# A change to a kernel

A Trainium2 kernel in raw Bass. Each change is traced through the code before it is run; then its result is given, and at the end why.

## The inputs

From the reference program:

~~~python
D_MODEL = 1024
BATCH = 1
SEQ = 512
DEPTH = 2
N_MIXERS = 2
HEAD_DIM = 128
N_MAIN_HEADS = 12
N_MEM_HEADS = 4
N_MEM = 256
INNER = (N_MAIN_HEADS + N_MEM_HEADS) * HEAD_DIM
MAIN_W = N_MAIN_HEADS * HEAD_DIM
MEM_W = N_MEM_HEADS * HEAD_DIM
RET_KEY_DIM = HEAD_DIM // 2
BLOCK_Q = 128
RET_CHUNK = 128
ROPE_BASE = 10000.0
EPS = 1e-6
NEG = -1e30
FOX_IN = 3 * MAIN_W + N_MAIN_HEADS + MEM_W + INNER
RET_IN = 2 * N_MAIN_HEADS * RET_KEY_DIM + MAIN_W + MEM_W + INNER
N_FOX = len(range(0, DEPTH, N_MIXERS))
N_RET = len(range(1, DEPTH, N_MIXERS))
DEPTH_2 = 1
GRID_W = 64
CTX_LEN = 256
D_HYENA = 512
D_GLA = D_MODEL - D_HYENA
GLA_HEADS = 4
GLA_DK = D_GLA // 2
GLA_DV = D_GLA
GLA_HEAD_DK = GLA_DK // GLA_HEADS
GLA_HEAD_DV = GLA_DV // GLA_HEADS
GATE_RANK = 16
GATE_NORMALIZER = 16.0
GLA_CHUNK = 64
SHORT_CONV = 3
FILTER_EMB = 33
FILTER_BANDS = (FILTER_EMB - 1) // 2
FILTER_HIDDEN = 64
FAST_DECAY_PCT = 0.3
SLOW_DECAY_PCT = 1.5
DECAY_TARGET = 1e-2
D_FF = 4 * D_MODEL
def setup_inputs(seed=0):
    out = dict(first_inputs(seed))
    for name, value in second_inputs(seed + 1).items():
        if name != "x":
            out[name + "_2"] = value
    return out
def setup_inputs(seed=0):
    import zlib
    import numpy as np
    out = dict(_drawn_inputs(seed))
    spreads = {}
    factors = {'mem_norm_g': 8.0,
     'ctx_2': 3.322,
     'c_ctx_2': 4.573,
     'conv_b_2': 4.389,
     'gk_w_fwd_2': 3.048,
     'gk_b_fwd_2': 8.0,
     'gk_w_bwd_2': 4.036,
     'gk_b_bwd_2': 8.0,
     'gla_norm_2': 8.0,
     'norm_mlp_2': 3.795}
    for name, (base, spread) in spreads.items():
        noise = np.random.default_rng([zlib.crc32(name.encode()), seed]).standard_normal(out[name].shape)
        drawn = base * np.exp(spread * noise) if base else spread * noise
        out[name] = __import__('jax').numpy.asarray(drawn.astype(out[name].dtype))
    for name, factor in factors.items():
        out[name] = (out[name] * factor).astype(out[name].dtype)
    return out
~~~

## The kernel

This version passes the check below. Parts that the changes do not touch are left out, as marked.

~~~python
import math
from contextlib import ExitStack
import numpy as np
import concourse.bass as bass
from concourse import mybir
ALU = mybir.AluOpType
ACT = mybir.ActivationFunctionType
AX = mybir.AxisListType
F32 = mybir.dt.float32
F32R = mybir.dt.float32r
BF16 = mybir.dt.bfloat16
U32 = mybir.dt.uint32
KB = 1024
BASE = 16640
NRAW, NW = 5, 3
T = 512
MAGIC = 12582912.0
TWO_PI_HI = 6.28125
# ... lines 19 to 24 stand in the diff
for _n, _w in (("g0", 8), ("g1", 8), ("gm", 8), ("gf", 8), ("gmix", 8), ("gmlp", 8), ("gfin", 8),
               ("bada", 48), ("cw", 36), ("cb", 12), ("hb", 4), ("gn", 1), ("bf", 1), ("c", 8),
               ("cc", 8), ("fr", 1), ("fb", 3), ("nt", 4)):
    PAR[_n] = (_at, _w)
    _at += _w
NPAR = _at
OUT2 = tuple((n, kh) for kh in range(2) for n in range(4))
# ... lines 32 to 107 left out
        self.at, self.complete = {}, False
# ... lines 109 to 118 left out
    def also(self, *name):
        self.marks.at[name] = self, self.n
    def last(self):
        return self, self.n
class Engine:
    def __init__(self, eng):
        self.eng, self.seen = eng, {}
    def wait_ge(self, *marks):
        for m in marks:
            if m and self.seen.get(m[0], 0) < m[1]:
                self.seen[m[0]] = m[1]
                self.eng.wait_ge(m[0].sem, m[1])
class Tally:
    def wait_ge(self, *a):
        pass
    def then_inc(self, *a):
        pass
# ... lines 136 to 189 left out
def build(nc, a, out, stack):
    done = Marks()
# ... lines 192 to 196 left out
    def at(name, shape, kb, dt=F32, extra=0):
        return nc.alloc_sbuf_tensor_at(name, shape, dt, offset=BASE + int(kb * KB) + extra)
    by_pe, by_dve, by_act, by_pool = (signal(n) for n in ("tensor_done", "vector_done", "scalar_done", "gpsimd_done"))
# ... lines 200 to 209 left out
    bank = [psum[:, i, :] for i in range(8)]
# ... lines 211 to 221 left out
    onesr = at("ones", [128, 128], 164.5, F32R)
    ones = onesr[:, :].bitcast(F32)
    mask = at("mask", [128, 128], 165)
    par = at("par", [128, NPAR], 165.5)
    o1 = 165.5 * KB + 4 * ((NPAR + 7) // 8 * 8)
    small = {}
    for n, w in (("eps", 8), ("sc", 8), ("scc", 8), ("mod", 48), ("modc", 16), ("gx", 8), ("gxc", 8), ("gx2", 8), ("gfx", 8),
                 ("mx", 8), ("nmx", 8), ("sum", 8), ("rs", 8), ("cq", 48), ("tq", 16)):
        small[n] = at(n, [128, w], 0, F32, int(o1))
# ... lines 231 to 237 stand in the diff
    cq = small["cq"][:, :].rearrange("p (i h) -> p i h", i=4)
    ada_acc = [at("ada%d" % i, [128, 1024], o) for i, o in enumerate((140, 144, 201.5, 104))]
    C0 = 167.5
    T1, T2 = at("T1", [128, T], C0 + 30), at("T2", [128, T], C0 + 32)
    R = at("R", [128, T], C0 + 38)
    ACC = at("ACC", [128, T], C0 + 24)
    ACC2 = at("ACC2", [128, T], C0 + 22)
# ... lines 245 to 289 left out
    R2 = at("R2", [128, T], C0 + 20)
# ... lines 291 to 309 left out
    RH = [R, at("RH", [128, T], 84)]
# ... lines 311 to 348 left out
    EM_TURN = {("ends", 0, 0): 1, ("ends", 0, 1): 0, ("decays", 0, 0): 1, ("decays", 0, 1): 0,
               ("decays", 1, 0): 1, ("decays", 1, 1): 2, ("ends", 1, 0): 3, ("ends", 1, 1): 0}
    turns = {}
    def temp(*name):
        return (T1, T2)[turns[name] % 2]
    def temp_free(*name):
        return done("temp", turns[name] - 2) if turns[name] > 2 else None
    def tensor(pe):
        free = {i: () for i in range(8)}
        def mm(dst, w, x, start, stop):
            return pe.eng.matmul(dst, w, x, start=start, stop=stop, skip_group_check=True)
        def turn(dst, x):
            return pe.eng.transpose(dst, x, ident[:, :])
        def fold(acc, g, n, h):
            b = 6 + h
            pe.wait_ge(done("ada", g, n), *free[b])
            for j in range(4):
                i = turn(bank[b][:, 128 * j:128 * j + 128], ada_acc[acc][:, 512 * h + 128 * j:512 * h + 128 * j + 128])
# ... lines 367 to 372 left out
        def features(tag, xh, xl, kts, first, last, banks, u, hi=nothing, lo=nothing, by_k=False, hooks=None, kh=0, keep=False):
# ... lines 374 to 467 left out
        def scales(tag, acc, n):
            pe.wait_ge(done("squared", tag), done("ones"), *free[6])
            mm(bank[6][:, 0:n], ones[:, :], acc[:, 0:n], True, True).then_inc(*by_pe("sum", tag))
            free[6] = (done("sum kept", tag),)
            pe.wait_ge(*free[7])
            for t in range(n // 128):
                i = mm(bank[7][:, t:t + 1], acc[:, 128 * t:128 * t + 128], ones[:, 0:1], t == 0, t == n // 128 - 1)
# ... lines 475 to 509 left out
        def mem_turn(l, h):
            pe.wait_ge(done("m probs", l, h))
            for j in range(2):
                b = (4, 7)[j]
                pe.wait_ge(*free[b])
                for i in range(4):
                    e = turn(bank[b][:, 128 * i:128 * i + 128], S4[:, i, 128 * j:128 * j + 128])
                e.then_inc(*by_pe("m turned", l, h, j))
                free[b] = (done("m pt", l, h, j),)
        def mem_attend(l, h):
# ... lines 520 to 524 left out
            free[5] = (done("z used", l, 12 + h),)
# ... lines 526 to 533 left out
        mem_keys(0, 0, 2, lambda: scales("x0", ACC, T))
        mem_keys(0, 1, 3)
        scales("mem", ACC2, 256)
# ... lines 537 to 556 left out
        for i in range(4):
            e = turn(bank[6][:, 128 * i:128 * i + 128], CT[:, 128 * i:128 * i + 128])
        e.then_inc(*by_pe("gates turned"))
        free[6] = (done("cq"),)
# ... lines 561 to 576 left out
        def fox_turn(h):
            pe.wait_ge(done("f probs", h))
            for j in (0, 1, 3, 2):
                b, o = BK[j], 0 if j != 3 else 384
                pe.wait_ge(*free[b])
                for i in range(j, 4):
                    c = o + 128 * (i - j)
                    e = turn(bank[b][:, c:c + 128], Sc[:, OFF_S[i] + 128 * j:OFF_S[i] + 128 * j + 128])
# ... lines 585 to 587 left out
        def fox_attend(h):
# ... lines 589 to 602 left out
            free[5] = (done("z used", 0, h),)
# ... lines 604 to 633 left out
        unit_f(("qm", 2), (0, 1), *hi_lo("x1"), by_k=1, beside=lambda: scales("x1", ACC, T))
# ... lines 635 to 645 left out
        def ret_scores(p):
            def both(*at_once):
# ... lines 648 to 656 left out
            both((0, 0), (0, 1))
            both((1, 0), (1, 1))
            both((2, 0), (3, 1))
            free[PLACE[0][0]] = (done("r pt", 2 * p, 0),)
            free[PLACE[0][2]] = (done("r pt", 2 * p + 1, 0),)
            both((3, 0), (2, 1))
            for j, odd in ((1, 1), (3, 1), (1, 0), (3, 0), (2, 0), (2, 1)):
                free[PLACE[j][2 * odd]] = (done("r pt", 2 * p + odd, j),)
        def ret_attend(h):
# ... lines 666 to 679 left out
            free[b] = (done("z used", 1, h) if h < 11 else done("l", "o", 1, h),)
        def ret_sum(h):
            pe.wait_ge(done("r squared", h), done("ones"), *free[6])
# ... lines 683 to 705 left out
        def filter_norm():
            pe.wait_ge(done("energy", 3), *free[4])
            for c in range(4):
                i = mm(bank[4][:, c:c + 1], EN[:, 128 * c:128 * c + 128], ones[:, 0:1], c == 0, c == 3)
# ... lines 710 to 728 left out
                    mm(bank[b], FTH[:, k, cs, c], xh[:, k, :], k == k0, False)
                    mm(bank[b], FTH[:, k, cs, c], xl[:, k, :], False, False)
                pe.wait_ge(done("dft low"))
                for k in (k0, k0 + 1):
                    i = mm(bank[b], FTL[:, k, cs, c], xh[:, k, :], False, k == k0 + 1)
                i.then_inc(*by_pe("spectrum", tag, ft, n))
        pe.wait_ge(done("energy", 3), done("taps low", 3))
        phases("filter", (URH, URL), (USH, USL), 0, SP_BANKS[0], (0, 1))
# ... lines 737 to 743 stand in the diff
        phases("filter", (URH, URL), (USH, USL), 0, SP_BANKS[0], (2, 3))
        phases("filter", (URH, URL), (USH, USL), 1, SP_BANKS[1])
        for ft in range(2):
            for n in range(4):
                free[SP_BANKS[ft][n]] = (done("spectrum kept", ft, n),)
        pe.wait_ge(*free[4])
        for k in range(2):
            mm(bank[4][0:1, :], FTH[:, k, 1, 0:1], URH[:, k, :], k == 0, False)
            i = mm(bank[4][0:1, :], FTH[:, k, 1, 0:1], URL[:, k, :], False, k == 1)
        i.then_inc(*by_pe("even sum"))
        free[4] = (done("even sum kept"),)
        def turn_u(c):
            b = 2 + c
            pe.wait_ge(done("u", c), *free[b])
            for k in range(4):
                ut = UT[:, c, :].rearrange("p (n two) -> p two n", two=2)[:, k // 2, 128 * (k % 2):128 * (k % 2) + 128]
                i = turn(bank[b][:, 128 * k:128 * k + 128], ut)
# ... lines 761 to 765 left out
        unit_f(("hx1", 0), (2, 3), *hi_lo("x2"), by_k=2)
# ... lines 767 to 774 left out
        pe.wait_ge(done("squared", "ctx"), *free[4])
        mm(bank[4][:, 0:256], ones[:, :], ACC[:, 0:256], True, True).then_inc(*by_pe("sum", "ctx"))
        free[4] = (done("sum kept", "ctx"),)
# ... lines 778 to 801 left out
        def both_gates(d):
            for n, (b, src, t0) in enumerate(((2, GR, 0), (3, GR, 2), (7, GC, 0))):
                pe.wait_ge(done("bias row", n // 2), done("gk"), *free[b])
# ... lines 805 to 823 left out
        for j in range(2):
            b = 5 + j
            pe.wait_ge(done("kept", ("gk", 0), j), *free[b])
            for k in range(4):
                i = turn(bank[b][:, 128 * k:128 * k + 128], kT[:, j, 128 * k:128 * k + 128])
# ... lines 829 to 837 left out
        def gla_context(i):
            hc = slice(128 * i, 128 * i + 128)
            pe.wait_ge(done("lg", 1, 2), done("masks in"), *free[3])
            for d, seq in enumerate((((0, 4, 0), (0, None, 1), (1, 4, 1)), ((0, 5, 0), (1, 5, 1), (1, None, 0)))):
                for n, (t, mk, s) in enumerate(seq):
                    o = 256 * d + 128 * t
                    e = mm(bank[3][:, o:o + 128], MS[:, mk, :] if mk else ones[:, :], LC[:, d, s, hc], d == 0 and n == 0,
# ... lines 845 to 899 left out
        def gla_sum(i, banks):
            for h in range(2):
                k = 4 + 2 * i + h
                pe.wait_ge(done("g squared", i, h), *free[banks[h]])
# ... lines 904 to 931 left out
        def first_shift():
            pe.wait_ge(done("shift sums"), *free[7])
            for j in range(2):
                i = mm(bank[7][:, j:j + 1], WA[:, 128 * j:128 * j + 128], ones[:, 0:1], j == 0, j == 1)
# ... lines 936 to 950 left out
        def first_tiles():
            pe.wait_ge(done("squared", "x3"), *free[6])
            mm(bank[6], ones[:, :], ACC[:, :], True, False)
        def first_scale():
            pe.wait_ge(done("last square", "x3"))
            mm(bank[6], ones[:, :], temp("last", "x3")[:, :], False, True).then_inc(*by_pe("sum", "x3"))
            by_pe.also("temp", turns["last", "x3"])
# ... lines 958 to 1007 left out
        def turn_out(t, half):
            b = END_BANKS[half][t]
            pe.wait_ge(*free[b], *((done("sums read"),) if b == 6 else ()))
            for k in range(4 * half, 4 * half + 4):
                pe.wait_ge(done("weighted", k))
                i = turn(bank[b][:, 128 * (k % 4):128 * (k % 4) + 128], XG[:, k, 128 * t:128 * t + 128])
            i.then_inc(*by_pe("turned out", t, half))
        pe.wait_ge(*free[6])
        for src, mark, last in ((ACC, done("squared", "x5"), False), (temp("last", "x5"), None, True)):
            pe.wait_ge(mark)
            for t in range(4):
                if last:
                    pe.wait_ge(done("last square half", t // 2))
                i = mm(bank[6][:, t:t + 1], src[:, 128 * t:128 * t + 128], ones[:, 0:1], not last and t == 0, last and t == 3)
# ... lines 1022 to 1029 left out
    def vector(dve):
        eng = dve.eng
        tt, ts = eng.tensor_tensor, eng.tensor_scalar
        now = {"q read": None, "s read": None, "pt read": None, "nmx free": None, "z read": None, "v read": None}
        ada_last, ada_free, silu = {}, {}, []
        def stt(dst, x, s, y, op0, op1):
            return eng.scalar_tensor_tensor(out=dst, in0=x, scalar=s, in1=y, op0=op0, op1=op1)
        count = [0]
        def turn(*name):
            count[0] += 1
            turns[name] = count[0]
            return temp(*name)
        def temp_used(*name):
            by_dve.also("temp", turns[name])
# ... lines 1044 to 1064 left out
        def ada(i, g, k):
            for n, acc in enumerate(ada_targets(g)):
# ... lines 1067 to 1070 left out
                else:
                    dve.wait_ge(done("raw", i), ada_last[acc])
                    stt(ada_acc[acc][:, :], x, c[:, k:k + 1], ada_acc[acc][:, :], ALU.mult, ALU.add).then_inc(*by_dve())
# ... lines 1074 to 1087 left out
        def add_square(tag, k, n, first=False, last=False, acc=ACC, free=None):
            q = turn("square", tag, k)
# ... lines 1090 to 1097 left out
            if last:
                by_dve.also("squared", tag)
        def scaled_low(tag, k, src, g, xh, xl):
            dve.wait_ge(done("h", tag, k))
            stt(xl[:, k, :], src[:, k, :], g, xh[:, k, :].bitcast(F32), ALU.mult, ALU.subtract).then_inc(*by_dve("l", tag, k))
        def store_q(tag, j, scale, rx):
            dve.wait_ge(done("unit", tag, j), done("scale", rx), now["q read"])
            stt(Qt[:, j, :], bank[j], -QSCALE, scale[:, :], ALU.mult, ALU.mult).then_inc(*by_dve("q", tag, j))
            by_dve.also("kept", tag, j)
        def gate_in(tag, j, dst, scale, rx):
            t = turn("gate", tag, j)
# ... lines 1109 to 1111 left out
            stt(dst, t[:, :], 1.0, dst, ALU.add, ALU.mult).then_inc(*by_dve("gated", tag, j))
            temp_used("gate", tag, j)
        def gate_plain(tag, j, b, dst):
            t = turn("gate", tag, j)
            dve.wait_ge(done("tanh", tag, j), *wide)
            stt(dst, t[:, :], 1.0, bank[b], ALU.add, ALU.mult).then_inc(*by_dve("gated", tag, j))
# ... lines 1118 to 1140 left out
        def finish(l, tile, out, gate, gated, b):
            t = turn("out", l, tile)
            dve.wait_ge(out, gated)
            dve.wait_ge(temp_free("out", l, tile))
            stt(t[:, :], bank[b], 0.5, gate, ALU.mult, ALU.mult).then_inc(*by_dve("z used", l, tile))
# ... lines 1146 to 1148 left out
                tt(OL[:, tile, :], t[:, :], OH[:, tile, :].bitcast(F32), ALU.subtract).then_inc(*by_dve("l", "o", l, tile))
                temp_used("out", l, tile)
        def mem_attend(l, h):
            now["pt read"] = done("m out", l, h)
            tag = ("zm", 2 * l + h // 2)
            finish(l, 12 + h, done("m out", l, h), Zt[:, h % 2, :], done("gated", tag, h % 2), 5)
        def mem_keep(l, j, b):
# ... lines 1156 to 1162 stand in the diff
        for k in range(8):
            scaled_low("x0", k, X, P("g0", k), HH, HL)
        dve.wait_ge(done("consts"))
        eng.tensor_copy(onesr[:, :], onesf[:, :]).then_inc(*by_dve("ones"))
        feed.split_next()
        feed.take()
        for k in range(8):
# ... lines 1170 to 1174 left out
        for kh in range(2):
            feed.take()
            for k in range(4 * kh, 4 * kh + 4):
                add_square("mem", k, 256, k == 0, k == 7, ACC2)
        for j in range(2):
            store_q(("qm", 0), j, R, "x0")
        feed.unit()
        dve.wait_ge(done("unit", "forget", 0), done("scale", "x0"))
        tt(CT[:, :], bank[4], R[:, :], ALU.mult).then_inc(*by_dve("kept", "forget", 0))
# ... lines 1184 to 1196 left out
        for j in range(2):
            gate_in(("zm", 0), j, Zt[:, j, :], R, "x0")
# ... lines 1199 to 1204 left out
        eng.tensor_tensor_scan(CT[:, :], ones[:, 0:1].to_broadcast([128, T]), CB[:, :], 0.0, ALU.mult,
# ... lines 1206 to 1213 left out
        for j in range(2):
            store_q(("qm", 1), j, R, "x0")
# ... lines 1216 to 1223 left out
        for j in range(2):
            gate_in(("zm", 1), j, Zt[:, j, :], R, "x0")
# ... lines 1226 to 1232 left out
        def fox_begin(h):
            for i in (3, 2, 0, 1):
# ... lines 1235 to 1238 left out
                if i:
                    stt(s[:, 0:n - 128], bank[b][:, o:o + n - 128], cq[:, i, h:h + 1], CB[:, 0:n - 128], ALU.subtract,
                        ALU.subtract).then_inc(*by_dve())
                dve.wait_ge(done("masked", h))
                stt(s[:, n - 128:n], bank[b][:, o + n - 128:o + n], cq[:, i, h:h + 1], CM[:, n - 128:n], ALU.subtract,
# ... lines 1244 to 1270 left out
        for p in range(6):
            feed.take()
            for j in range(2):
                dve.wait_ge(done("unit", ("fk", p), j), now["q read"] if p else None)
                tt(Kt[:, j, :], bank[j], R[:, :], ALU.mult).then_inc(*by_dve("kept", ("fk", p), j))
# ... lines 1276 to 1282 left out
            for j in range(2):
                store_q(("fq", p), j, R, "x0")
# ... lines 1285 to 1290 left out
            for t in range(3):
# ... lines 1292 to 1294 left out
                stt(VL[:, t, :], bank[t // 2][:, 256 * (t % 2):256 * (t % 2) + 256], rcol[:, 2 + t:3 + t],
# ... lines 1296 to 1299 left out
            for j in range(2):
                gate_in(("fz", p), j, Zt[:, j, :], R, "x0")
# ... lines 1302 to 1306 left out
        def project_out(l, steps):
            tag = ("x1", "x2")[l]
# ... lines 1309 to 1315 left out
            def squares(t):
                add_square(tag, t, T, t == 0, t == 7, free=free)
                if l == 1:
                    add_square("x2 gf", t, T, t == 0, t == 7, ACC2)
# ... lines 1320 to 1361 left out
        def rotate(p):
            read = done("r scored", p - 1, 2, 1) if p else done("m scored", 1, 3, 3)
            t = turn("rotate q", p)
            dve.wait_ge(done("kept", ("rqk", p), 0), turned, temp_free("rotate q", p))
# ... lines 1366 to 1372 left out
            t = turn("rotate k", p)
            dve.wait_ge(temp_free("rotate k", p))
# ... lines 1375 to 1384 left out
        def values_low(p, t):
            dve.wait_ge(done("rv high", p, 2 * (t // 2) + 1), done("r out", 2 * p - 1) if p else done("m out", 1, 3))
            stt(RVL[:, t, :], bank[t // 2][:, 256 * (t % 2):256 * (t % 2) + 256], rcol[:, 2 + t:3 + t],
# ... lines 1388 to 1405 left out
        def ret_square(h):
            dve.wait_ge(done("r square", h))
            tt(OL[:, h, :], SQ[:, :], OH[:, h, :].bitcast(F32), ALU.subtract).then_inc(*by_dve("r squared", h))
        def ret_norm(h):
            gated = done("gated", ("rz", h // 2), h % 2)
            dve.wait_ge(done("r scale", h), gated)
            tt(R[:, :], R[:, :], Zt[:, h % 2, :], ALU.mult).then_inc(*by_dve())
            if h < 11:
                finish(1, h, by_dve.last(), R[:, :], None, (5, 7)[h % 2])
                return
            dve.wait_ge(by_dve.last())
            stt(bank[7], bank[7], 0.5, R[:, :], ALU.mult, ALU.mult).then_inc(*by_dve("z used", 1, h))
            dve.wait_ge(done("h", "o", 1, h), done("z used", 1, h))
# ... lines 1419 to 1438 left out
        def filter_layer(l):
# ... lines 1440 to 1445 left out
            for part in (TWO_PI_HI, TWO_PI_LO):
                dve.wait_ge(by_dve.last())
                stt(FH[:, :], FA[:, :], -part, FH[:, :], ALU.mult, ALU.add).then_inc(*by_dve())
# ... lines 1449 to 1479 left out
        for i, at_step in enumerate(((1, 0), (1, 1), (1, 2))):
            steps[at_step] = [lambda i=i: filter_layer(i)]
        for i, at_step in enumerate(((2, 0), (2, 1), (2, 2), (3, 0))):
            steps[at_step] = [lambda i=i: filter_taps(i)]
        steps[(2, 1)].insert(0, lambda: taps_low(0))
        steps[(2, 2)].insert(0, lambda: taps_low(1))
        steps[(3, 0)].insert(0, lambda: taps_low(2))
        steps[(3, 1)][:0] = [lambda: taps_low(3), dft_low]
        project_out(1, steps)
        x2_done = by_dve.last()
        dve.wait_ge(done("ada done", 5, 0))
        stt(gx[:, :], mod[:, 8:16], 1.0, P("gmix", 0, 8), ALU.add, ALU.mult).then_inc(*by_dve())
        m = by_dve.last()
        stt(gx2[:, :], mod[:, 32:40], 1.0, P("gmlp", 0, 8), ALU.add, ALU.mult).then_inc(*by_dve())
        dve.wait_ge(m)
        tt(gfx[:, :], gx[:, :], P("gf", 0, 8), ALU.mult).then_inc(*by_dve())
        stt(gxc[:, :], modc[:, 8:16], 1.0, P("gmix", 0, 8), ALU.add, ALU.mult).then_inc(*by_dve("gains"))
        def keep_spectrum(ft):
# ... lines 1498 to 1500 left out
        def normed(tag, src, gain, scale, n, bias, xh, xl):
            def low(k):
                t = temp("normed", tag, k)
                dve.wait_ge(done("h", tag, k), done("even sum") if tag == "x2" and k > 3 else None)
                stt(xl[:, k, 0:n], t[:, 0:n], bias[:, k:k + 1], xh[:, k, 0:n].bitcast(F32), ALU.add,
                    ALU.subtract).then_inc(*by_dve("l", tag, k))
                temp_used("normed", tag, k)
            for k in range(8):
                t = turn("normed", tag, k)
                dve.wait_ge(temp_free("normed", tag, k))
                stt(t[:, 0:n], src[:, k, 0:n], gain[:, k:k + 1], scale[:, 0:n], ALU.mult,
                    ALU.mult).then_inc(*by_dve("normed", tag, k))
                if k:
                    low(k - 1)
# ... lines 1515 to 1528 stand in the diff
        eng.tensor_copy(KS[0:1, 2, :], bank[4][0:1, :]).then_inc(*by_dve("even sum kept"))
        def scale_x(ks):
            for k in ks:
                stt(X[:, k, :], X[:, k, :], P("gf", k), R[:, :], ALU.mult, ALU.mult).then_inc(*by_dve())
            by_dve.also("x2 scaled")
        def conv(tag, j, b, c, dst):
            b3, d3 = (v.rearrange("p (r w) -> p r w", w=64) for v in (bank[b], dst))
            dve.wait_ge(done("conv", tag, j))
            stt(d3[:, :, 1:64], b3[:, :, 0:63], P("cw", c), d3[:, :, 1:64], ALU.mult, ALU.add).then_inc(*by_dve())
            dve.wait_ge(by_dve.last())
            stt(d3[:, :, 0:63], b3[:, :, 1:64], P("cw", 24 + c), d3[:, :, 0:63], ALU.mult, ALU.add).then_inc(*by_dve("kept", tag, j))
        def keep_u(c):
# ... lines 1541 to 1544 left out
        for half in range(2):
# ... lines 1546 to 1554 left out
            for j in range(2):
                c = 2 * half + j
                t = turn("conv", c)
# ... lines 1558 to 1563 left out
        for k in range(8):
            add_square("ctx", k, 256, k == 0, k == 7, free=done("sum", "x2"))
# ... lines 1566 to 1621 left out
        dve.wait_ge(done("gains"), done("scale", "ctx"))
        normed("ctx", CX, gxc, R, 256, modc, CH, CL)
        feed.unit()
        def hyena_out(c):
            t = turn("hyena", c)
            dve.wait_ge(done("inverse kept", c))
            stt(t[:, :], UT[:, c, :], P("hb", c), t[:, :], ALU.mult, ALU.add).then_inc(*by_dve())
# ... lines 1629 to 1638 left out
        for n, x in enumerate((GR, GC)):
            dve.wait_ge(done("kept", ("latent", "latent ctx")[n], 0))
            eng.memset(x[64:65, :], 1.0).then_inc(*by_dve("bias row", n))
        for j in range(2):
            gate_plain(("og", 0), j, 2 + j, OG[:, j, :])
        def both_gates(d):
            tiles = [turn("decay", d, n) for n in range(2)] + [T3]
            for n, (b, dst) in enumerate(((2, LG[:, d, 0:2, :]), (3, LG[:, d, 2:4, :]), (7, LC[:, d, :, :]))):
                dve.wait_ge(done("decay log", d, n), *wide)
                stt(dst.rearrange("p t n -> p (t n)"), bank[b], 0.0, tiles[n][:, :], ALU.min,
# ... lines 1649 to 1653 left out
        eng.tensor_copy(kT[:, 1, :], bank[1]).then_inc(*by_dve("kept", ("gk", 0), 1))
# ... lines 1655 to 1676 left out
        def gla_step(i, n):
            for d in range(2):
                last = 64 * (n if d == 0 else 7 - n) + (63 if d == 0 else 0)
                dve.wait_ge(done("step", i, n, 1), done("state", i, d, n), done("ep", i, d))
                stt(SS[d][:, n + 1, :], SS[d][:, n, :], EP[i][d][:, last:last + 1], bank[6 + d][:, 0:256], ALU.mult,
# ... lines 1682 to 1690 left out
        def gla_square(i, h):
            k, t = 4 + 2 * i + h, turn("g square", i, h)
            dve.wait_ge(done("g square", i, h))
            tt(YL[:, k, :], t[:, :], YH[:, k, :].bitcast(F32), ALU.subtract).then_inc(*by_dve("g squared", i, h))
            temp_used("g square", i, h)
        def gla_norm(i, h, banks):
            head = 2 * i + h
            dve.wait_ge(done("g scale", i, h), done("gated", ("og", i), h))
            stt(RH[h][:, :], RH[h][:, :] if i else bank[banks[h]], P("gn"), OG[:, head, :], ALU.mult,
                ALU.mult).then_inc(*by_dve("g weight", i, h))
            t = turn("g out", i, h)
            dve.wait_ge(by_dve.last(), temp_free("g out", i, h))
            stt(t[:, :], bank[4 + h], 0.5, RH[h][:, :], ALU.mult, ALU.mult).then_inc(*by_dve("g out", i, h))
        def gla_low(i, h):
            k, t = 4 + 2 * i + h, temp("g out", i, h)
# ... lines 1706 to 1755 left out
        for k in range(8):
# ... lines 1757 to 1759 left out
            else:
                dve.wait_ge(by_dve.last())
                stt(WA[:, :], x, sh, WA[:, :], ALU.mult, ALU.add).then_inc(*by_dve())
        by_dve.also("shift sums")
        def out2_keep(n):
            for j in range(2):
                t, b = 2 * n + j, OUT_BANKS[n][j]
                dve.wait_ge(done("unit", ("out2", n), j), done("x2 scaled"))
                stt(X[:, t, :], bank[b], mod[:, 16 + t:17 + t], X[:, t, :], ALU.mult, ALU.add).then_inc(*by_dve("kept", ("out2", n), j))
                if t == 7:
                    turn("last", "x3")
# ... lines 1771 to 1786 left out
        def norm_half(ks, kh):
            def low(k):
                dve.wait_ge(done("h", "x4", k))
                stt(HL[:, k, :], bank[4 + k % 2], mod[:, 24 + k:25 + k], HH[:, k, :].bitcast(F32), ALU.add,
                    ALU.subtract).then_inc(*by_dve("l", "x4", k))
            for k in ks:
                dve.wait_ge(done("scale rows", "x3"), done("l", "x4", k - 2) if k > 1 else None, *(done("half", ("up", 0), kh, j) for j in range(2)))
                stt(bank[4 + k % 2], X[:, k, :], gx2[:, k:k + 1], bank[7], ALU.mult, ALU.mult).then_inc(*by_dve("x4", k))
# ... lines 1795 to 1798 left out
        for j in range(2):
            dve.wait_ge(done("unit", ("up", 0), j), done("scale", "x3"))
            tt(E[j][:, :], bank[j], R[:, :], ALU.mult).then_inc(*by_dve("kept", ("up", 0), j))
# ... lines 1802 to 1814 left out
        def x_sums(kh):
# ... lines 1816 to 1820 left out
            stt(XS[1][:, 0, :, :], b22, -1.0, b12, ALU.mult, ALU.subtract).then_inc(*by_dve())
# ... lines 1822 to 1830 left out
        def seven(u):
# ... lines 1832 to 1841 left out
            for j in (1, 0):
                k = 2 * (u % 2) + j
                t = turn("hidden", u // 2, k)[:, :].rearrange("p (a c) -> p a c", a=2)
                dve.wait_ge(done("relu", u // 2, k))
                stt(t, of_seven(j), 0.0, t, ALU.max, ALU.mult).then_inc(*by_dve("f", u // 2, k))
                by_dve.also("kept", ("up", u), j)
        def up(u):
# ... lines 1849 to 1855 left out
            for j in range(2):
                k = 2 * (u % 2) + j
                t = turn("hidden", g, k)
# ... lines 1859 to 1869 left out
        def down(g, n):
            for j in range(2):
# ... lines 1872 to 1875 left out
                if g == 7 and t == 7:
                    for h in range(2):
                        c = slice(256 * h, 256 * h + 256)
                        stt(X[:, t, c], bank[DOWN_BANKS[n % 2][j]][:, c], mod[:, 40 + t:41 + t], X[:, t, c], ALU.mult, ALU.add).then_inc(*by_dve("last tile", h))
                    by_dve.also("kept", ("down", g, n), j)
                    turn("last", "x5")
                    continue
                stt(X[:, t, :], bank[DOWN_BANKS[n % 2][j]], mod[:, 40 + t:41 + t], X[:, t, :], ALU.mult, ALU.add).then_inc(*by_dve("kept", ("down", g, n), j))
# ... lines 1884 to 1899 left out
    def scalar(act):
        eng = act.eng
        now = {"s read": None, "sm free": None, "pt read": None, "v read": None, "sq free": None, "tables": None}
        def fn(dst, src, f, **k):
            return eng.activation(dst, src, f, **k)
        def copy(dst, src):
            return eng.activation(dst, src, ACT.Copy)
        def tables(name):
            if now["tables"] != name:
                now["tables"] = name
                eng.preload_act_table_set(name)
# ... lines 1911 to 1927 left out
        def square(tag, k, src, n, *marks, scale=1.0):
            q = temp("square", tag, k)
            act.wait_ge(*marks, temp_free("square", tag, k))
            fn(q[:, 0:n], src, ACT.Square, scale=scale).then_inc(*by_act("square", tag, k))
        def last_square(tag, src, mark):
            q = temp("last", tag)
            act.wait_ge(mark, temp_free("last", tag))
            fn(q[:, :], src, ACT.Square).then_inc(*by_act("last square", tag))
        def scales(tag, n, dst, c, free=None):
            b = bank[6]
            tables(LOGS)
            act.wait_ge(done("sum", tag), done("eps"), free)
            fn(dst, b[:, 0:n], ACT.Ln, scale=1.0 / 1024, bias=eps[:, 0:1]).then_inc(*by_act("sum kept", tag))
# ... lines 1941 to 1943 left out
            fn(rc, bank[7][:, 0:n // 128], ACT.Ln, scale=1.0 / 1024, bias=eps[:, 0:1]).then_inc(*by_act("sum col kept", tag))
# ... lines 1945 to 1948 left out
        def rstd(mark, kept, made, b, n, dst, dim, *free):
            tables(LOGS)
            act.wait_ge(mark, done("eps"), *free)
            fn(dst, bank[b][:, 0:n], ACT.Ln, scale=1.0 / dim, bias=eps[:, 0:1]).then_inc(*by_act(*kept))
            act.wait_ge(by_act.last())
            fn(dst, dst, ACT.Exp, scale=-0.5).then_inc(*by_act(*made))
        def tanh_kept(tag, j, dst):
            t = temp("gate", tag, j)
            tables(TANHS)
            act.wait_ge(done("kept", tag, j), temp_free("gate", tag, j))
            fn(t[:, :], dst, ACT.Tanh, scale=0.5).then_inc(*by_act("tanh", tag, j))
        def tanh_bank(tag, j, b):
            t = temp("gate", tag, j)
            tables(TANHS)
            act.wait_ge(done("unit", tag, j), temp_free("gate", tag, j))
            fn(t[:, :], bank[b], ACT.Tanh, scale=0.5).then_inc(*by_act("tanh", tag, j))
        def mem_begin(l, h):
            act.wait_ge(done("m least", l, h), now["s read"], now["sm free"])
            for i in range(4):
                fn(S4[:, i, :], bank[2 + i // 2][:, 256 * (i % 2):256 * (i % 2) + 256], ACT.Exp, bias=nmx[:, i:i + 1],
# ... lines 1969 to 1974 left out
        def finish(l, tile):
            t = temp("out", l, tile)
            act.wait_ge(done("z used", l, tile))
# ... lines 1978 to 2000 left out
        scales("x0", T, R[:, :], 2)
# ... lines 2002 to 2004 left out
        fn(CB[:, :], CT[:, :], ACT.Abs, bias=P("bf")).then_inc(*by_act("gate abs"))
# ... lines 2006 to 2008 left out
        tables(TANHS)
# ... lines 2010 to 2012 left out
        tables(LOGS)
        act.wait_ge(m, done("eps"))
        fn(CB[:, :], CB[:, :], ACT.Ln, bias=one).then_inc(*by_act("gate log"))
# ... lines 2016 to 2038 left out
        def fox_begin(h):
            for i in (3, 2, 0, 1):
                s = Sc[:, OFF_S[i]:OFF_S[i] + 128 * (i + 1)]
                act.wait_ge(done("f least", h, i), now["sm free"])
                fn(s, s, ACT.Exp, bias=nmx[:, i:i + 1], scale=-1.0, accum_out=sm[:, i:i + 1]).then_inc(*by_act("f exp", h, i))
# ... lines 2044 to 2087 left out
        def project_out(l, steps):
            tag = ("x1", "x2")[l]
            def squares(n, j):
                t, m = 2 * n + j, done("kept", ("out", l, n), j)
                square(tag, t, X[:, t, :], T, m, now["pt read"])
                if l == 1:
                    square("x2 gf", t, X[:, t, :], T, m, scale=P("gf", t))
# ... lines 2095 to 2128 left out
        def ret_square(h):
# ... lines 2130 to 2133 left out
            now["sq free"] = done("r squared", h)
        def ret_rstd(h):
            rstd(done("r sum", h), ("r sum kept", h), ("r scale", h), 6, T, R[:, :], 128,
                 *((done("z used", 1, h - 1),) if h else (done("f out", 11), done("gated", ("fz", 5), 1))))
# ... lines 2138 to 2180 left out
        def filter_layer(l):
            act.wait_ge(done("phase", l))
            now["tables"] = None
            fn(FH[:, :], FH[:, :], ACT.Sin).then_inc(*by_act("sine", l))
        def filter_taps(t):
            tables(LOGS)
# ... lines 2187 to 2198 left out
        def filter_norm():
            tables(LOGS)
            act.wait_ge(done("energy sum"))
            fn(chs, bank[4][:, 0:4], ACT.Ln, bias=eps[:, 0:1]).then_inc(*by_act("energy kept"))
# ... lines 2203 to 2211 left out
        def last_finish():
            act.wait_ge(done("z used", 1, 11))
# ... lines 2214 to 2221 left out
        def keep_spectrum(ft):
            for n in (0, 2):
                act.wait_ge(done("spectrum", "filter", ft, n), done("unit", ("out", 1, 3), 1))
                copy(KS[:, 4 * ft + n, :], bank[SP_BANKS[ft][n]]).then_inc(*by_act("spectrum kept", ft, n))
        def normed_high(tag, n, bias, xh):
            for k in range(8):
                t = temp("normed", tag, k)
                act.wait_ge(done("normed", tag, k), done("even sum") if tag == "x2" and k > 3 else None)
                fn(xh[:, k, 0:n], t[:, 0:n], ACT.Identity, bias=bias[:, k:k + 1]).then_inc(*by_act("h", tag, k))
# ... lines 2231 to 2237 stand in the diff
        keep_spectrum(0)
        normed_high("x2", T, mod, HH)
        keep_spectrum(1)
        def conv(tag, j, b, c, dst, *marks):
            act.wait_ge(done("unit", tag, j), *marks)
            fn(dst, bank[b], ACT.Identity, scale=P("cw", 12 + c), bias=P("cb", c)).then_inc(*by_act("conv", tag, j))
        def keep_u(c):
            act.wait_ge(done("u turned", c), done("even sum"), done("normed", "x2", 7))
            copy(UKH[:, :, 128 * c:128 * c + 128], bank[2 + c].rearrange("p (k q) -> p k q", k=4)).then_inc(*by_act("uk high", c))
        for half in range(2):
            o = 2 - 2 * half
            feed.unit()
            for j in range(2):
                conv(("hx1", half), j, o + j, 4 + 2 * half + j, X1[:, j, :], done("sum", "x2"), done("energy", 3),
                     done("even sum"), done("sum", "x2 gf"), done("u", 1) if half else None)
# ... lines 2253 to 2256 left out
            for j in range(2):
                c = 2 * half + j
                conv(("hv", half), j, j, 8 + c, temp("conv", c)[:, :], temp_free("conv", c))
# ... lines 2260 to 2267 left out
        rstd(done("sum", "ctx"), ("sum kept", "ctx"), ("scale", "ctx"), 4, 256, R[:, 0:256], 1024, done("x2 scaled"))
# ... lines 2269 to 2278 left out
        def hyena_out(c):
            t = temp("hyena", c)
            act.wait_ge(done("inverse", c), done("filter scale"), temp_free("hyena", c))
# ... lines 2282 to 2295 left out
        def both_gates(d):
            tiles = [temp("decay", d, n) for n in range(2)] + [T3]
            tables(LOGS)
            for n, b in enumerate((2, 3, 7)):
                act.wait_ge(done("gate", d, n), temp_free("decay", d, n) if n < 2 else done("lg", 0, 2) if d else None)
# ... lines 2301 to 2305 left out
            for n, t in enumerate(tiles):
                fn(t[:, :], t[:, :], ACT.Ln, bias=one).then_inc(*by_act("decay log", d, n))
# ... lines 2308 to 2319 left out
        def gla_ends(i, d):
            turn = EM_TURN["ends", i, d]
            free = {(1, 0): done("unit", ("og", 1), 1), (1, 1): done("ki", 0, 1)}.get((i, d))
            act.wait_ge(done("ends", i, d), free)
            fn(EM[turn][:, :], bank[6 + d], ACT.Exp, scale=0.0625).then_inc(*by_act("ends kept", i, d))
# ... lines 2325 to 2335 left out
        def gla_square(i, h):
            k, t = 4 + 2 * i + h, temp("g square", i, h)
            act.wait_ge(done("across", 1) if i else done("within", 0, 1, h), temp_free("g square", i, h))
# ... lines 2339 to 2341 left out
        def gla_rstd(i, banks):
            tables(LOGS)
            for h in range(2):
                act.wait_ge(done("g sum", i, h), done("g out", 0, h) if i else done("unit", ("og", 1), 1))
                fn(RH[h][:, :], bank[banks[h]], ACT.Ln, scale=1.0 / 128, bias=eps[:, 0:1]).then_inc(*by_act("g sum kept", i, h))
# ... lines 2347 to 2349 left out
        def gla_norm(i, h):
            k, t = 4 + 2 * i + h, temp("g out", i, h)
# ... lines 2352 to 2399 left out
        def first_scale():
            tables(LOGS)
            act.wait_ge(done("sum", "x3"))
            fn(R[:, :], bank[6], ACT.Ln, scale=1.0 / 1024, bias=eps[:, 0:1]).then_inc(*by_act("sum kept", "x3"))
            act.wait_ge(by_act.last(), done("shift kept"))
            fn(bank[7], R[:, :], ACT.Exp, scale=-0.5).then_inc(*by_act("scale rows", "x3"))
            fn(R[:, :], R[:, :], ACT.Exp, scale=-0.5).then_inc(*by_act("scale", "x3"))
        feed.unit(first_scale)
        def norm_high(ks):
            for k in ks:
                act.wait_ge(done("x4", k))
                fn(HH[:, k, :], bank[4 + k % 2], ACT.Identity, bias=mod[:, 24 + k:25 + k]).then_inc(*by_act("h", "x4", k))
        norm_high(range(0, 4))
        for j in range(2):
            act.wait_ge(done("kept", ("up", 0), j), done("shift kept"))
            fn(E[j][:, :], E[j][:, :], ACT.Relu, bias=SH[:, j:j + 1]).then_inc(*by_act("relu", 0, j))
# ... lines 2416 to 2423 left out
        def up(u):
            feed.unit()
            g = u // 2
            if u >= SEVEN:
                act.wait_ge(done("seven", u, 1, 0), done("kept", ("up", u - 1), 0) if u > SEVEN else done("x sums", 1))
                copy(PS[:, 0, :], bank[2][:, 256:512]).then_inc(*by_act("first product", u))
                for j in (1, 0):
                    k = 2 * (u % 2) + j
                    act.wait_ge(done("seven summed", u, j), temp_free("hidden", g, k))
                    fn(temp("hidden", g, k)[:, :].rearrange("p (a c) -> p a c", a=2), of_seven(j), ACT.Relu).then_inc(*by_act("relu", g, k))
                for k in (2 * (u % 2) + 1, 2 * (u % 2)):
                    high(g, k, temp("hidden", g, k))
# ... lines 2436 to 2438 left out
            for j in range(2):
                k = 2 * (u % 2) + j
                t = temp("hidden", g, k)
                act.wait_ge(done("unit", ("up", u), j), temp_free("hidden", g, k))
# ... lines 2443 to 2449 left out
            for k in (2 * (u % 2), 2 * (u % 2) + 1) if u > 1 else ():
                high(g, k, temp("hidden", g, k))
# ... lines 2452 to 2454 left out
        def down(g, n):
            if (g, n) == (7, 0):
                fn(sm[:, 0:1], one, ACT.Sqrt).then_inc(*by_act())
            if (g, n) != (0, 0):
                feed.take()
            for j in range(2):
                t, m = 2 * n + j, done("kept", ("down", g, n), j)
                if g == 7 and t == 7:
                    q = temp("last", "x5")
                    act.wait_ge(temp_free("last", "x5"))
# ... lines 2465 to 2476 left out
        fn(col[:, 0:4], bank[6][:, 0:4], ACT.Sqrt, scale=1.0 / 1024, bias=eps[:, 0:1]).then_inc(*by_act("root"))
# ... lines 2478 to 2487 left out
    def gpsimd(pool):
        tt = pool.eng.tensor_tensor
# ... lines 2490 to 2505 left out
        def finish(l, tile):
            if not low_by_dve(l, tile):
                t = temp("out", l, tile)
                pool.wait_ge(done("h", "o", l, tile), done("z used", l, tile))
                tt(OL[:, tile, :], t[:, :], OH[:, tile, :].bitcast(F32), ALU.subtract).then_inc(*by_pool("l", "o", l, tile))
                by_pool.also("temp", turns["out", l, tile])
# ... lines 2512 to 2518 left out
        for k in range(8):
            q = temp("square", "mem", k)
            pool.wait_ge(done("mem in", k // 4), temp_free("square", "mem", k))
# ... lines 2522 to 2588 left out
        for c in (1, 2):
            t = temp("hyena", c)
            pool.wait_ge(done("h", "y", c), done("hyena", c))
            tt(YL[:, c, :], t[:, :], YH[:, c, :].bitcast(F32), ALU.subtract).then_inc(*by_pool("l", "y", c))
            by_pool.also("temp", turns["hyena", c])
# ... lines 2594 to 2622 left out
        def up(u):
            feed.unit()
            g = u // 2
            for k in (1, 0) if u >= SEVEN else (0, 1):
                k += 2 * (u % 2)
                if low(g, k, temp("hidden", g, k)):
                    by_pool.also("temp", turns["hidden", g, k])
# ... lines 2630 to 2770 left out
    done.complete = True
# ... lines 2772 to 2787 left out
def constants():
# ... lines 2789 to 2823 left out
    return dict(dft=dft, idft=idft, fz=fz, masks=masks, dec=dec, rot=rot, cst=np.concatenate([ident, np.ones((128, 128), np.float32), mask], 1))
def layout(x):
# ... lines 2826 to 2837 left out
    for k, v in (("g0", n["norm_g"][0]), ("g1", n["norm_g"][1]), ("gm", n["mem_norm_g"]), ("gf", n["final_norm_g"]),
# ... lines 2839 to 2893 left out
~~~

## The check

Each version is built for the chip and then run in the instruction-level simulator with its race detector on. The run must end, and the outputs must be finite and agree with the reference within bounds. A version can fail by a data race, a semaphore race, a deadlock, NaN or inf, wrong values, a read of memory that it has not written, or a refusal by the build. The simulator fills memory that was never written with NaN and refuses most reads of bytes that still belong to an earlier tile.

## Change 1, to the kernel above

~~~diff
--- before.py
+++ after.py
@@ -19,6 +19,7 @@
 TWO_PI_LO = 2.0 * math.pi - 6.28125
 PI_BELOW = 3.1415925
 QSCALE = 1.0 / math.sqrt(128.0)
+EPS = 1e-6
 LOGS, TANHS = "natural_log_exp_and_others", "exp_and_others"
 PAR = {}
 _at = 0
@@ -231,7 +232,7 @@
         o1 += 4 * w
     assert o1 <= 167.5 * KB, o1
     eps, mod, modc = small["eps"], small["mod"], small["modc"]
-    one = eps[:, 1:2]
+    one, eps2 = eps[:, 1:2], eps[:, 2:3]
     nmx, sm, rs = small["nmx"], small["sum"], small["rs"]
     gx, gxc, gx2, gfx = small["gx"], small["gxc"], small["gx2"], small["gfx"]
     rcol, chs, SH, col = small["tq"], small["tq"][:, 0:4], small["rs"], small["tq"]
@@ -737,7 +738,7 @@
         feed.split_next()
         pe.wait_ge(done("squared", "x2"), *free[6])
         mm(bank[6], ones[:, :], ACC[:, :], True, True).then_inc(*by_pe("sum", "x2"))
-        free[6] = (done("sum kept", "x2"),)
+        free[6] = (done("sum kept", "x2"), done("sum kept", "x2 gf"))
         pe.wait_ge(done("squared", "x2 gf"), *free[7])
         mm(bank[7], ones[:, :], ACC2[:, :], True, True).then_inc(*by_pe("sum", "x2 gf"))
         free[7] = (done("sum kept", "x2 gf"),)
@@ -1156,7 +1157,8 @@
             dve.wait_ge(done("unit", ("km", l, j), 0), done("scale", "mem"))
             tt(km[l][:, 2 * j:2 * j + 2, :], bank[b].rearrange("p (n t) -> p n t", n=2),
                RM[:, 0:1, :].to_broadcast([128, 2, 256]), ALU.mult).then_inc(*by_dve("kept", ("km", l, j), 0))
-        eng.memset(eps[:, 0:1], 1e-6).then_inc(*by_dve())
+        eng.memset(eps[:, 0:1], EPS).then_inc(*by_dve())
+        eng.memset(eps2, EPS * EPS).then_inc(*by_dve())
         eng.memset(one, 1.0).then_inc(*by_dve("eps"))
         eng.memset(Z0[:, :], 0.0).then_inc(*by_dve("zeros"))
         feed.split_next()
@@ -1515,14 +1517,10 @@
             low(7)
         feed.split_next()
         t = turn("second scale")
-        dve.wait_ge(done("scale", "x2"), temp_free("second scale"))
-        tt(t[:, :], R[:, :], R[:, :], ALU.mult).then_inc(*by_dve())
-        dve.wait_ge(by_dve.last(), done("sum", "x2 gf"))
-        tt(t[:, :], bank[7], t[:, :], ALU.mult).then_inc(*by_dve("sum kept", "x2 gf"))
+        dve.wait_ge(done("sum", "x2"), done("sum", "x2 gf"), temp_free("second scale"))
+        stt(t[:, :], bank[6], EPS, bank[7], ALU.mult, ALU.add).then_inc(*by_dve("sum kept", "x2 gf"))
         keep_spectrum(0)
-        dve.wait_ge(done("second scale"))
-        tt(R2[:, :], R2[:, :], R[:, :], ALU.mult).then_inc(*by_dve())
-        dve.wait_ge(by_dve.last(), x2_done)
+        dve.wait_ge(done("second scale"), x2_done)
         normed("x2", X, gfx, R2, T, mod, HH, HL)
         keep_spectrum(1)
         dve.wait_ge(done("even sum"), done("spectrum kept", 0, 2))
@@ -2231,7 +2229,7 @@
         feed.split_next()
         rstd(done("sum", "x2"), ("sum kept", "x2"), ("scale", "x2"), 6, T, R[:, :], 1024, done("z used", 1, 11))
         act.wait_ge(done("sum kept", "x2 gf"))
-        fn(R2[:, :], temp("second scale")[:, :], ACT.Ln, scale=1.0 / 1024, bias=eps[:, 0:1]).then_inc(*by_act())
+        fn(R2[:, :], temp("second scale")[:, :], ACT.Ln, scale=1.0 / 1024, bias=eps2).then_inc(*by_act())
         by_act.also("temp", turns["second scale",])
         act.wait_ge(by_act.last())
         fn(R2[:, :], R2[:, :], ACT.Exp, scale=-0.5).then_inc(*by_act("second scale"))
~~~

### Trace

1. The diff, hunk by hunk.
   - Globals: adds `EPS = 1e-6`.
   - Small tiles: adds `eps2 = eps[:, 2:3]`, column 2 of the `eps` tile.
   - `tensor`: `free[6]` after `sum x2` gains `done("sum kept", "x2 gf")`.
   - `vector`, start: the memset of `eps[:, 0:1]` takes `EPS`, and a new memset fills `eps2` with `EPS * EPS`.
   - `vector`, second scale: the waits on `scale x2` and the product `R*R` go. One `stt` now reads bank 6 and bank 7 into `t`. The product `R2*R` and its wait go.
   - `scalar`: the Ln for `R2` takes `bias=eps2`.

2. `eps2`: is it in bounds and written before its read? The list gives `("eps", 8)`, so columns 0 to 7 exist. Column 0 holds EPS, column 1 is `one` and column 2 was unused in the printed lines. The memset of `eps2` precedes the memset of `one`, which carries the mark `"eps"`. Both raise the same Vector counter, so the mark's value lies above the increment of the `eps2` memset. The scalar engine waits `done("eps")` inside `rstd` just before this Ln. The value 1e-12 is a normal fp32 number. No tile is added, so no space grows.

3. Algebra. Let S be the column sum of x² (bank 6) and G that of (x·gf)² (bank 7).
   - Before: R = (S/1024 + e)^-1/2, t = G·R², and R2·R = R·(G·R²/1024 + e)^-1/2.
   - Dividing through by R² gives (G/1024 + e·(S/1024 + e))^-1/2, which is ((G + e·S)/1024 + e²)^-1/2.
   - After: t = bank6·EPS + bank7, then Ln with scale 1/1024 and bias e², then Exp with scale -0.5.
   The two agree, and dropping the `R2*R` product is correct.

4. Waits removed with the old block. `normed("x2", X, gfx, R2, ...)` reads only R2. `scale_x` later reads R, which the scalar engine finishes under the mark `("scale", "x2")`. That mark is earlier on `by_act` than `"second scale"`, on which the vector engine still waits, so a wait for the later value covers it. `x2_done` is still waited on. The in-place Exp of R2 follows its Ln through `by_act.last()`. These close.

5. Could the new waits form a cycle? The vector engine waits on `sum x2`, `sum x2 gf` and a free temp. The tensor engine issues both sums back to back, waiting only on `squared` marks and on bank releases that come earlier. The scalar engine does `rstd` first, then waits on `sum kept x2 gf`, which the new `stt` increments. The `stt` does not wait on that Ln. The new entry in `free[6]` holds only the next user of bank 6, after both readers. No cycle appears.

6. Operand legality of `stt(t[:, :], bank[6], EPS, bank[7], ALU.mult, ALU.add)`. `in0` is `bank[6]` and `in1` is `bank[7]`, both slices of `psum`. The Trainium skill's page "PSUM — Partial Sum Buffer" states that a VectorE instruction may take at most one tensor input from PSUM, and that with two the second reads as zeros with no error reported. The old line had `bank[7]` and the SBUF tile `t`, which was legal. On the chip, G would be lost: t = 1e-6·S, so R2 would be far too large. Whether the builder stops this operand pair is not shown in any printed line.

7. Who else touches bank 6 at that time? The scalar side runs `rstd(done("sum", "x2"), ("sum kept", "x2"), ("scale", "x2"), 6, T, R[:, :], ...)`. Its first instruction is `fn(dst, bank[b][:, 0:n], ACT.Ln, ...)` with b = 6 and n = 512, the whole bank on all 128 partitions. It starts on `sum x2`, `eps` and `z used 1, 11`. The new vector `stt` reads all of bank 6 after `sum x2`, `sum x2 gf` and the temp.

8. Does anything order those two reads? The vector engine does not wait on `("sum kept", "x2")` nor on `("scale", "x2")`. The Ln does not wait on `("sum kept", "x2 gf")`; the scalar wait on that mark stands after `rstd`. Could `temp_free("second scale")` supply the order? It is the release of a temp two turns back, an older user, and the scalar `rstd` has no part in it. `sum x2 gf` is a tensor mark that depends on squares and on bank 7's earlier release, not on this Ln. `z used 1, 11` puts the Ln after an earlier vector instruction, which is the wrong direction. So the reads are unordered. Before the change, `dve.wait_ge(done("scale", "x2"), ...)` preceded everything, and the vector engine never read bank 6 here.

9. Does a pair of reads matter? The same skill page says two different engines on one bank and quadrant raise `PSUM_COLLISION`, with a ScalarE read against a VectorE read included, and colliding readers mostly return wrong data. The kernel honours this elsewhere: `values_low` waits on `done("rv high", p, 2 * (t // 2) + 1)`, the last scalar read of the bank, even for the even t. The author's addition to `free[6]` orders the tensor engine's next write, not these two readers.

10. Can the overlap be ruled out by time? The `stt` starts after one more 512-column fp32 product than the Ln. Nothing guarantees that it has ended.

11. Weighing. The algebra, the new constant and the released waits on R all hold. Two faults remain in the one `stt`: two PSUM tensor inputs, and an unordered read of bank 6 against the scalar Ln. The printed lines fully establish the second. The first would be met earlier if the builder rejects the operand pair, or would show as wrong values. The forecast is a reported conflict on PSUM bank 6 between the Vector and Scalar engines, with a build refusal as the nearest alternative.

Verdict before the run: it fails with a data race (chance of passing: 10 in 100).

### Result

The version was refused by the build.

~~~text
AssertionError: scalar_tensor_tensor: in0 and in1 cannot both be in PSUM; an instruction reads at most one non-scalar input from PSUM (copy one to SBUF first)
  line 2774, in build: @block.vector
  line 2776, in _: vector(Engine(eng))
  line 1521, in vector: stt(t[:, :], bank[6], EPS, bank[7], ALU.mult, ALU.add).then_inc(*by_dve("sum kept", "x2 gf"))
  line 1037, in stt: return eng.scalar_tensor_tensor(out=dst, in0=x, scalar=s, in1=y, op0=op0, op1=op1)
~~~

## Trying a fix

Step 6 found it: line 1521 gives `scalar_tensor_tensor` `bank[6]` as in0 and `bank[7]` as in1, which the assertion refuses. A repair can bring one sum into SBUF first, and also order the read of bank 6 behind the Ln, which step 8 found missing.

~~~diff
--- before.py
+++ after.py
@@ -1519,5 +1519,7 @@
         t = turn("second scale")
         dve.wait_ge(done("sum", "x2"), done("sum", "x2 gf"), temp_free("second scale"))
-        stt(t[:, :], bank[6], EPS, bank[7], ALU.mult, ALU.add).then_inc(*by_dve("sum kept", "x2 gf"))
+        eng.tensor_copy(t[:, :], bank[7]).then_inc(*by_dve())
+        dve.wait_ge(by_dve.last(), done("sum kept", "x2"))
+        stt(t[:, :], bank[6], EPS, t[:, :], ALU.mult, ALU.add).then_inc(*by_dve("sum kept", "x2 gf"))
         keep_spectrum(0)
         dve.wait_ge(done("second scale"), x2_done)
~~~

Each instruction now reads one bank, and the sum is unchanged. The wait on `done("sum kept", "x2")` puts the read of bank 6 after the scalar Ln, which waits on no later Vector mark, so no cycle arises. Both banks are released only by the later `stt`. No tile is added. A left-out line that uses column 2 of `eps`, or that relied on a removed wait, is the remaining risk, and a small one. Chance of passing: 90 in 100.

The patched version passed the check.

The run confirms that the build takes the operands and that the check finds no race, deadlock or wrong value; the patched version was not run on a chip. The patch cures the fault. The copy of bank 7 answers the refusal, at the price of a second Vector instruction; the added wait orders the `stt` behind the scalar `Ln` on bank 6. Making that `Ln` wait for the `stt` would be another order. No run tested the added wait on `done("sum kept", "x2")` alone.

## Why change 1 failed

A VectorE instruction takes at most one tensor input from PSUM, by the build's assertion and by the Trainium skill's page on PSUM. `EPS` is an immediate and does not count as one. The replaced line, `tt(t[:, :], bank[7], t[:, :], ALU.mult)`, kept within the rule: one input in PSUM and one in SBUF. The assertion fires while `vector` is traced, before any simulated run.

On a chip. The build refuses this version, so no program exists and nothing reaches a chip.

The trace in hindsight. The finding was in hand: step 6 quotes the `stt`, sees both tensor inputs in PSUM and cites the rule. It then leaves open "Whether the builder stops this operand pair", and step 11 ranks the refusal behind the bank 6 conflict. The check lists a refusal by the build among the ways to fail. Such a refusal comes before any simulated run, so it outranks a race that needs a run.

The unordered pair of steps 7 and 8 does follow from the printed waits: neither the scalar `Ln` nor the `stt` waits for the other. No run shows it as a fault. The patched version does not have it, since its `stt` waits on `done("sum kept", "x2")`, the mark of that `Ln`.

Step 9 calls `done("rv high", ...)` the last scalar read of the bank. The printed lines do not show which engine raises that mark, so the comparison is unproved. Step 4 says that `normed("x2", X, gfx, R2, ...)` reads only R2, but it also reads `X` and `gfx`. The removed `by_dve.last()` wait had covered the write of `gfx`, and `x2_done` is taken before that write. In the patched version, as in the failing one, `done("second scale")` still covers it, because the scalar engine first waits on the later Vector mark `("sum kept", "x2 gf")`. The algebra of step 3 recounts correctly.

To carry over. When a change rewrites a Vector instruction with two tensor inputs, note the memory of each. If both lie in PSUM, forecast a build refusal ahead of any race the same instruction opens.
